# A change to a kernel

A Trainium2 kernel in Tile. Each change is traced through the code before it is run; then its result is given, and at the end why.

## The inputs

From the reference program:

~~~python
D_MODEL = 1024
BATCH = 1
SEQ = 1024
DEPTH = 1
CHUNK = 64
N_META = 16
HEAD_DIM = 64
H_FOX = 8
H_RWKV = 8
W_FOX = H_FOX * HEAD_DIM
W_RWKV = H_RWKV * HEAD_DIM
LORA_W = 64
LORA_A = 64
LORA_G = 128
N_RWKV_IN = 3 * W_RWKV + LORA_W + LORA_A + LORA_G
N_GATES = 2 * D_MODEL
N_IN = 3 * W_FOX + H_FOX + N_RWKV_IN + N_GATES
D_FF = 2816
CONV_W = 3
Q_BLOCK = 128
NORM_EPS = 1e-6
GN_EPS = HEAD_DIM * 1e-5
IN_SPLITS = (W_FOX, 2 * W_FOX, 3 * W_FOX, 3 * W_FOX + H_FOX, 3 * W_FOX + H_FOX + N_RWKV_IN)
RWKV_SPLITS = (W_RWKV, 2 * W_RWKV, 3 * W_RWKV, 3 * W_RWKV + LORA_W, 3 * W_RWKV + LORA_W + LORA_A)
kernel_name = 'hybrid_fox_rwkv7_streaming_block'
_first_inputs = setup_inputs
~~~

## The kernel

This version passes the check below. Parts that the changes do not touch are left out, as marked.

~~~python
import math
from contextlib import ExitStack, nullcontext
import concourse.bass as bass
import concourse.tile as tile
from concourse import mybir
# ... lines 6 to 11 stand in the diff
PSUM = bass.MemoryType.PSUM
DRAM = bass.MemoryType.DRAM
P = 128
D = 1024
KD = 8
SEQ = 1024
N_META = 16
L = 1040
NCH = 17
LP = NCH * 64
D_FF = 2816
NORM_EPS = 1e-6
GN_EPS = 64 * 1e-5
KAPPA = math.exp(-0.5)
NP_ = 4
T0 = 14
LT = L - T0
CW = [(14, 356), (356, 698), (698, 1040)]
CF = [(16, 356), (356, 698), (698, 1040)]
GS = [4, 4, 4, 4, 3, 3]
# ... lines 32 to 38 stand in the diff
                  ("k_k", 4), ("k_a", 4), ("r_k", 4), ("gn_w", 4), ("gn_b", 4), ("gate_b", 16),
                  ("conv", 132), ("f_b", 1)):
    _PCOLS[_name] = (_n, _w)
    _n += _w
NPAR = _n
class K:
    pass
def constants(S):
    nc, A, cp = S.nc, S.A, S.cp
    par = cp.tile([P, NPAR], F32, name="par")
    nc.sync.dma_start(out=par[:], in_=A["par"])
    S.par = lambda name, i=0: par[:, _PCOLS[name][0] + i:_PCOLS[name][0] + i + 1]
    S.pr = lambda name: par[:, _PCOLS[name][0]:_PCOLS[name][0] + _PCOLS[name][1]]
    S.ident = cp.tile([P, P], F32, name="ident")
# ... lines 53 to 62 stand in the diff
    def lin(src, n, a, b):
        t = cp.tile([P, n], F32, name="lin_" + src)
        nc.gpsimd.tensor_scalar(out=t[:], in0=S.pr(src), scalar1=a, scalar2=b, op0=ALU.mult, op1=ALU.add)
        return t
# ... lines 67 to 72 stand in the diff
    S.qg8 = lin("qg", 1, 0.125, 0.0)
    S.bo = cp.tile([P, P], F32, name="bo")
    nc.sync.dma_start(out=S.bo[:], in_=A["bo"])
    S.bo64 = cp.tile([P, P], F32, name="bo64")
    nc.gpsimd.tensor_scalar(out=S.bo64[:], in0=S.bo[:], scalar1=1.0 / 64, scalar2=0.0, op0=ALU.mult, op1=ALU.add)
    S.cmask = cp.tile([P, P], F32, name="cmask")
    nc.sync.dma_start(out=S.cmask[:], in_=A["cmask"])
    amf = S.wp.tile([P, P], F32, name="amf", tag="wf", bufs=3)
    nc.sync.dma_start(out=amf[:], in_=A["amask"])
    S.identb = cp.tile([P, P], BF16, name="identb")
    nc.gpsimd.tensor_copy(out=S.identb[:], in_=S.ident[:])
    S.amask = cp.tile([P, P], BF16, name="amaskb")
    nc.gpsimd.tensor_copy(out=S.amask[:], in_=amf[:])
def stage0(S, p0):
    nc, tc = S.nc, S.tc
    S.w0 = []
    S.xhi = {}
    S.xh = [S.xp.tile([P, L + 2], F32R, name="xh", tag="x") for _ in range(KD)]
    S.xl = [S.xp.tile([P, L + 2], F32R, name="xl", tag="x") for _ in range(KD)]
    for k in range(KD):
        nc.gpsimd.memset(S.xh[k][:, 0:2].bitcast(F32), 0.0)
        nc.gpsimd.memset(S.xl[k][:, 0:2].bitcast(F32), 0.0)
    U = lambda name: p0.tile([P, 390], F32, name=name, tag="u", bufs=NU)
    xs = []
    for c, (t0, t1) in enumerate(G):
        n = t1 - t0
        if c == 0:
            tl = [p0.tile([P, 2, 384], F32, name="xt", tag=("ar", "bk")[k % 2], bufs=2) for k in range(4)]
            for k in range(4):
                nc.sync.dma_start(out=tl[k][:, :, :n], in_=S.A["xT"][:, 2 * k:2 * k + 2, t0:t1])
            xs.append([tl[k // 2][:, k % 2] for k in range(KD)])
            constants(S)
        else:
            tl = [U("xt") for _ in range(KD)]
            for k in range(KD):
                nc.sync.dma_start(out=tl[k][:, :n], in_=S.A["xT"][:, k, t0:t1])
            xs.append(tl)
        S.w0.append(wload(S, S.A["w_rw"][c], KD) if c < 2 else wload(S, S.A["w_rw"][c], KD, S.gp, "g", 1, 2))
    constants2(S)
    def stats(c):
        n = G[c][1] - G[c][0]
        xt = xs[c]
        sq = []
        na = 2
        for k in range(KD):
            with tc.issue_after(S.xhi[k].ins) if c == 1 else nullcontext():
                sq.append(U("sq"))
                nc.scalar.activation(out=sq[k][:, :n], in_=xt[k][:, :n], func=AF.Square)
# ... lines 121 to 137 stand in the diff
        ps = pss[c]
        n = t1 - t0
        xt = xs[c]
        for k in range(KD):
            nc.vector.scalar_tensor_tensor(out=xt[k][:, :n], in0=xt[k][:, :n], scalar=S.par("norm_mix", k),
                                           in1=ps[:, :n], op0=ALU.mult, op1=ALU.mult)
            S.xhi[k] = nc.scalar.copy(out=S.xh[k][:, 2 + t0:2 + t1], in_=xt[k][:, :n])
            nc.gpsimd.tensor_tensor(out=S.xl[k][:, 2 + t0:2 + t1], in0=xt[k][:, :n],
                                    in1=S.xh[k][:, 2 + t0:2 + t1], op=ALU.subtract)
# ... lines 147 to 155 stand in the diff
        wf = pool.tile([P, 4, P], F32, name="wf", tag=tag + "f", bufs=fb)
        nc.sync.dma_start(out=wf[:, :n], in_=src[:, h:h + n])
        wh = pool.tile([P, 4, P], F32R, name="wh", tag=tag + "h", bufs=wb)
        wl = pool.tile([P, 4, P], F32R, name="wl", tag=tag + "l", bufs=wb)
        nc.scalar.copy(out=wh[:, :n], in_=wf[:, :n])
        nc.gpsimd.tensor_tensor(out=wl[:, :n], in0=wf[:, :n], in1=wh[:, :n], op=ALU.subtract)
        for k in range(n):
            res.append((wh[:, k], wl[:, k]))
    return res
def mm3(S, ps, w, x, first=True, last=True, mark=False):
    nc = S.nc
    n = len(w)
    for k in range(n):
        (wh, wl), (xh, xl) = w[k], x[k]
        nc.tensor.matmul(ps, lhsT=wh, rhs=xh, start=first and k == 0, stop=False)
        nc.tensor.matmul(ps, lhsT=wh, rhs=xl, start=False, stop=False)
        ins = nc.tensor.matmul(ps, lhsT=wl, rhs=xh, start=False, stop=last and k == n - 1)
    if mark:
        S.last_pe = ins
# ... lines 175 to 177 left out
    S.psb = {k: v.split() for k, v in use.items()}
    S.psn = {k: 0 for k in use}
    S.half = {}
# ... lines 181 to 183 left out
def psum(S, tag):
    slots = S.psb[tag]
    n = S.psn[tag] % len(slots)
    S.psn[tag] += 1
    t = slots[n]
    if n and slots[n - 1] == t:
        return S.half[tag][:, 512:1024]
    S.half[tag] = slot(S, t, tag)
    return S.half[tag][:, 0:512]
def split(S, pool, src, tag, shape, hi_eng=None, lo_eng=None, bufs=None):
# ... lines 194 to 196 left out
    nc.scalar.copy(out=h[:], in_=src)
    (lo_eng or nc.gpsimd).tensor_tensor(out=l[:], in0=src, in1=h[:], op=ALU.subtract)
    return h, l
def rw_tile(S, pool, mt, z, w, c):
    nc = S.nc
    mu, mu1 = S.par("mu", mt), S.mu1[:, mt:mt + 1]
    t0, t1 = G[c]
# ... lines 204 to 212 stand in the diff
    x = p1.tile([P, 32, 32], F32, name="x", bufs=1)
    nc.gpsimd.memset(x[32:64], 0.0)
    for f in range(2):
        ps = psum(S, "am")
        for t in range(16):
            for k in range(2):
                nc.tensor.matmul(ps[64 * k:64 * k + n, 32 * t:32 * t + 32], lhsT=at[:, :, 32 * k + 16 * f + t],
                                 rhs=S.ident[0:64, 32 * k:32 * k + 32], start=True, stop=True)
        for k in range(2):
            r = slice(64 * k, 64 * k + n)
# ... lines 223 to 225 left out
    tmp = p1.tile([P, 240], F32, name="xm", bufs=1)
# ... lines 227 to 232 left out
    for i, (t0, nt) in enumerate(((0, 11), (11, 11), (22, 10))):
        ps = psum(S, "am")
# ... lines 235 to 238 left out
        for k in range(2):
            r = slice(32 * k, 32 * k + 32)
            cp = nc.scalar.copy if (i + k) % 2 else nc.vector.tensor_copy
# ... lines 242 to 244 left out
    for f in range(2):
        ps = psum(S, "am")
        pv = ps.rearrange("p (h t) -> p h t", t=32)
        for j in range(16):
            nc.tensor.matmul(pv[32:64, j], lhsT=at[0:32, 16 * f + j, 32:64], rhs=hs[0:32, 16 * f + j], start=True, stop=True,
                             tile_position=(0, 32))
        nc.scalar.copy(out=hs[32:64, 16 * f:16 * f + 16], in_=pv[32:64])
    for f in range(2):
        ps = psum(S, "am")
        pv = ps.rearrange("p (h t) -> p h t", t=32)
        for j in range(16):
            nc.tensor.matmul(pv[0:32, j], lhsT=hs[32:64, 16 * f + j], rhs=at[32:64, 16 * f + j, 32:64], start=True, stop=True,
                             tile_position=(32, 0))
        nc.scalar.copy(out=at[0:32, 16 * f:16 * f + 16, 32:64], in_=pv[0:32])
    nc.sync.dma_start(out=S.t_d[p], in_=at[:])
def stage1(S):
# ... lines 261 to 271 stand in the diff
        def pads(*tiles):
            for t in tiles:
                nc.gpsimd.memset(t[:, 272:320], 0.0)
        for c in stage0(S, p1):
            t0, t1 = G[c]
            rw_tile(S, p1, 0, sg[:, t0:t1], S.w0[0], c)
            nc.scalar.activation(out=sg[:, t0:t1], in_=sg[:, t0:t1], func=AF.Tanh, scale=0.5)
# ... lines 279 to 311 stand in the diff
            nc.scalar.copy(out=g[:, :n], in_=ps[:, :n])
            nc.sync.dma_start(out=S.g_d[p, :, t0:t1], in_=g[:, :n])
            nc.gpsimd.tensor_scalar(out=sw[:, :n], in0=sw[:, :n], scalar1=0.5, scalar2=0.5, op0=ALU.mult, op1=ALU.add)
            if c == 2:
                pads(sw, tha)
            return sw, tha
        def unit(p, c, zk, zr, zv, sw, tha, at):
            pc = slice(p * P, (p + 1) * P)
            t0, t1 = G[c]
            n = t1 - t0
            nch = -(-n // 64)
            N = 64 * nch
            c0 = t0 // 64
            cs = U("cs")
            nc.vector.tensor_tensor_scan(out=cs[:, :N], data0=mask[:, :N], data1=sw[:, :N], initial=0.0, op0=ALU.mult, op1=ALU.add)
            kf = U("kf")
            nc.scalar.activation(out=kf[:, :N], in_=tha[:, :N], func=AF.Identity, scale=S.kah[:, p:p + 1], bias=S.kab[:, p:p + 1])
            nc.vector.tensor_tensor(out=kf[:, :N], in0=kf[:, :N], in1=zk[:, :N], op=ALU.mult)
            kk = U("kk")
            nc.scalar.activation(out=kk[:, :n], in_=zk[:, :n], func=AF.Square, scale=S.par("k_k", p))
            ex3 = U("ex")
# ... lines 333 to 360 stand in the diff
            nc.vector.scalar_tensor_tensor(out=kk[:, :N], in0=tha[:, :N], scalar=1.0, in1=kk[:, :N], op0=ALU.add, op1=ALU.mult)
            nc.vector.scalar_tensor_tensor(out=bk[:, :nch, 0:64], in0=v3(kk, nch), scalar=0.5, in1=v3(ei, nch), op0=ALU.mult, op1=ALU.mult)
            for b0 in range(0, nch, 3):
                nb = min(3, nch - b0)
                am = p1.tile([P, 3, 2, P], F32, name="am", bufs=2)
                for e in range(2):
                    r = slice(64 * e, 64 * e + 64)
                    ps = psum(S, "am")
                    for j in range(nb):
                        nc.tensor.matmul(ps[:, j * P:(j + 1) * P], lhsT=bk[r, b0 + j, :], rhs=ar[r, b0 + j, :], start=True, stop=True)
                    nc.vector.tensor_tensor(out=am[:, :nb, e], in0=ps[:, :nb * P].rearrange("p (c t) -> p c t", t=P),
                                            in1=S.cmask[:].unsqueeze(1).broadcast_to([P, nb, P]), op=ALU.mult)
                cc = c0 + b0
                nc.gpsimd.tensor_copy(out=at[:, 2 * cc:2 * (cc + nb)].rearrange("p (c e) t -> p c e t", e=2), in_=am[0:64, :nb, :, 0:64])
                nc.sync.dma_start(out=S.am_d[cc:cc + nb, :, 2 * p:2 * p + 2, :].rearrange("c s h t -> s c (h t)"),
                                  in_=am[:, :nb].rearrange("p c h t -> p c (h t)"))
            for b0 in range(0, nch, 3):
                ps = psum(S, "tp")
                nb = min(3, nch - b0)
# ... lines 380 to 385 left out
            rk = U("rk")
            nc.vector.scalar_tensor_tensor(out=rk[:, :n], in0=zr[:, :n], scalar=S.par("r_k", p), in1=kf[:, :n], op0=ALU.mult, op1=ALU.mult)
            ps = psum(S, "aux")
            nc.tensor.matmul(ps[:, :n], lhsT=S.bo[:], rhs=rk[:, :n], start=True, stop=True)
            bon = U("bon")
            nc.vector.tensor_tensor(out=bon[:, :n], in0=ps[:, :n], in1=zv[:, :n], op=ALU.mult)
            nc.sync.dma_start(out=S.bon_d[p, :, t0:t1], in_=bon[:, :n])
            ps = psum(S, "tp")
            nb = N // P
            for j in range(-(-N // P)):
                rows = min(P, N - j * P)
                nc.tensor.transpose(ps[:rows, j * P:(j + 1) * P], zv[:, j * P:j * P + rows], S.ident[:])
            vt = U("vt")
            nc.scalar.copy(out=vt[:, :nb * P], in_=ps[:, :nb * P])
            nc.sync.dma_start(out=S.v_d[t0:t0 + nb * P, pc].rearrange("(b q) t -> q b t", q=P),
                              in_=vt[:, :nb * P].rearrange("p (b t) -> p b t", t=P))
# ... lines 402 to 418 stand in the diff
    S.nc.gpsimd.memset(uv[0:64], 0.0)
    ar = S.rp.tile([P, 4, P], F32, name="ar", bufs=2)
    S.nc.sync.dma_start(out=ar[:], in_=S.ar_d[c])
    return uv, ar
def rw_am(S, c):
    am = S.rp.tile([P, 8, P], F32, name="am", bufs=2)
    S.nc.sync.dma_start(out=am[:], in_=S.am_d[c])
    tt = S.rp.tile([64, 8, 64], F32, name="tt", bufs=2)
    S.nc.sync.dma_start(out=tt[:].rearrange("s (p e) t -> s p (e t)", p=4),
                        in_=S.t_d[:, :, 2 * c:2 * c + 2, :].rearrange("p s e t -> s p (e t)"))
    return am, tt
def rw_bkt(S, c):
    bkt = S.rp.tile([P, 4, P], F32, name="bkt", bufs=2)
    S.nc.sync.dma_start(out=bkt[:], in_=S.bkt_d[c].rearrange("s (q k) -> s q k", k=P))
    return bkt
def rw_chain(S, c):
    nc, rp = S.nc, S.rp
    if c == 0:
        S.am, S.uv, S.bkt = rw_am(S, 0), rw_uv(S, 0), rw_bkt(S, 0)
    (am, tt), (uv, ar), bkt = S.am, S.uv, S.bkt
    if c < NCH - 1:
        S.am, S.uv = rw_am(S, c + 1), rw_uv(S, c + 1)
    z = S.z
    E = lambda h: slice(64 * (h % 2), 64 * (h % 2) + 64)
    ps = psum(S, "ch")
# ... lines 444 to 447 left out
        S.last_pe = nc.tensor.matmul(pv[:, h], lhsT=am[:, h, 0:64], rhs=uv[:, h, :], start=z is None, stop=True)
# ... lines 449 to 452 left out
    ps = psum(S, "ch")
    pu = ps[0:64].rearrange("p (h v) -> p h v", v=64)
    for h in range(8):
        S.last_pe = nc.tensor.matmul(pu[:, h], lhsT=tt[:, h, :], rhs=pt[:, h, :], start=True, stop=True)
# ... lines 457 to 460 left out
    if c < NCH - 1:
        ps = psum(S, "ch")
# ... lines 463 to 468 left out
        for e in range(2):
# ... lines 470 to 474 left out
            else:
                nc.vector.tensor_tensor(out=zn[r, e::2], in0=pz[r], in1=wcb, op=ALU.mult)
        fill(S, 1)
        yield 2.5
    ps = psum(S, "ch")
    py = ps[:, :256].rearrange("p (q t) -> p q t", t=64)
    for h in range(8):
        if z is not None:
            nc.tensor.matmul(py[E(h), h // 2, :], lhsT=z[:, h, :], rhs=ar[:, h // 2, 64:128], start=True, stop=False)
        nc.tensor.matmul(py[E(h), h // 2, :], lhsT=uv[:, h, :], rhs=am[:, h, 64:128], start=z is None, stop=True)
    yt = rp.tile([P, 4, 64], F32, name="yt", bufs=1)
    nc.scalar.copy(out=yt[:], in_=py)
    n = min(64, L - 64 * c)
    nc.sync.dma_start(out=S.y_d[:, :, 64 * c:64 * c + n].rearrange("q p t -> p q t"), in_=yt[:, :, :n])
    S.z = zn
    yield 2.5
def forget(S, ap):
# ... lines 492 to 498 stand in the diff
    n = 348
    T = lambda nm, tag: ap.tile([P, n], F32, name=nm, tag=tag, bufs=1)
    fl, l, e, cr = T("fl", "k20"), T("l", "k10"), T("e", "k21"), T("cr", "k11")
    for t in (fl, l, cr):
        nc.gpsimd.memset(t[:] if t is not cr else t[:, 0:2], 0.0)
    C = [(slice(32 * c, 32 * c + 8), t0, t1) for c, (t0, t1) in enumerate(CHA)]
    for r, t0, t1 in C:
        ps = psum(S, "mm")
        for k in range(KD):
            for x in (S.xh, S.xl):
                nc.tensor.matmul(ps[0:40, :t1 - t0], lhsT=w[:, k, 0:40], rhs=x[k][:, t0 + 2:t1 + 2],
                                 start=k == 0 and x is S.xh, stop=k == KD - 1 and x is S.xl)
        nc.scalar.activation(out=fl[r, :t1 - t0], in_=ps[0:8, :t1 - t0], func=AF.Identity, bias=S.par("f_b")[0:8])
        nc.scalar.copy(out=l[r, :t1 - t0], in_=ps[32:40, :t1 - t0])
    nc.vector.tensor_tensor(out=fl[:], in0=fl[:], in1=l[:], op=ALU.add)
    w = T("w", "avt")
# ... lines 515 to 517 left out
    nc.scalar.activation(out=l[:], in_=w[:], func=AF.Ln)
    nc.vector.scalar_tensor_tensor(out=e[:], in0=w[:], scalar=-1.0, in1=e[:], op0=ALU.add, op1=ALU.subtract)
    nc.vector.reciprocal(out=w[:], in_=w[:])
    nc.vector.tensor_tensor(out=e[:], in0=e[:], in1=w[:], op=ALU.mult)
# ... lines 522 to 524 left out
    nc.vector.tensor_tensor_scan(out=e[:], data0=w[:], data1=l[:], initial=0.0, op0=ALU.mult, op1=ALU.add)
# ... lines 526 to 528 left out
    nc.vector.tensor_scalar(out=e[:], in0=e[:], scalar1=cr[:, 0:1], scalar2=cr[:, 1:2], op0=ALU.add, op1=ALU.add)
    nc.vector.tensor_scalar(out=e[:], in0=e[:], scalar1=-1.0, scalar2=None, op0=ALU.mult)
    fh = ap.tile([P, n], F32R, name="fh", tag="k11", bufs=1)
    nc.scalar.copy(out=fh[:], in_=e[:])
    nc.vector.tensor_tensor(out=l[:], in0=e[:], in1=fh[:], op=ALU.subtract)
# ... lines 534 to 545 stand in the diff
    mm3(S, ps[:, :n], w, xwin(S, t0 + 2, n), mark=True)
    fill(S, 1)
    raw = ap.tile([P, 348], F32, name="raw", bufs=2)
    nc.scalar.copy(out=raw[:, :n], in_=ps[:, :n])
# ... lines 550 to 562 stand in the diff
    wv = wload(S, S.A["w_qkv"][3 * p + 2], KD)
    vt = ap.tile([P, 9, P], F32, name="avt", bufs=1)
    for b0, (t0, t1) in zip((0, 3, 6), CV):
        ps = psum(S, "mm")
# ... lines 567 to 570 left out
        ps = psum(S, "t")
        for j in range(3):
            rows = min(P, t1 - t0 - j * P)
            nc.tensor.transpose(ps[:rows, j * P:(j + 1) * P], v[:, j * P:j * P + rows], S.ident[:])
        nb = 3 if rows == P else 2
        nc.vector.tensor_copy(out=vt[:, b0:b0 + nb], in_=ps[:, :nb * P].rearrange("p (b t) -> p b t", t=P))
        if nb < 3:
            nc.vector.tensor_copy(out=vt[:rows, b0 + nb], in_=ps[:rows, nb * P:(nb + 1) * P])
        yield 4.0
    wk = wload(S, S.A["w_qkv"][3 * p + 1], KD)
    k1 = [ap.tile([P, L], F32R, name=f"k1{e}", bufs=1) for e in range(2)]
    k2 = [ap.tile([66, L], F32R, name=f"k2{e}", bufs=1) for e in range(2)]
    for e in range(2):
# ... lines 584 to 590 stand in the diff
            nc.vector.tensor_copy(out=k1[e][o, t0:t1], in_=k1[e][r, t0:t1])
            nc.gpsimd.tensor_tensor(out=k2[e][0:64, t0:t1], in0=kn[r, :n], in1=k1[e][r, t0:t1], op=ALU.subtract)
        yield 4.2
    wq = wload(S, S.A["w_qkv"][3 * p], KD)
# ... lines 595 to 601 stand in the diff
            r = slice(64 * e, 64 * e + 64)
            nc.scalar.copy(out=q2[e][0:64, :n], in_=qn[r, :n])
            nc.vector.tensor_copy(out=q1[e][0:64, :n], in_=q2[e][0:64, :n])
            if e == 0:
                nc.gpsimd.tensor_tensor(out=q1[e][64:128, :n], in0=qn[r, :n], in1=q2[e][0:64, :n], op=ALU.subtract)
            else:
                nc.scalar.copy(out=q1[e][64:128, :n], in_=qn[r, :n])
                nc.gpsimd.tensor_tensor(out=q1[e][64:128, :n], in0=qn[r, :n], in1=q1[e][64:128, :n], op=ALU.subtract)
        return q1, q2
    order = (2, 1, 0) if p == NP_ - 1 else (0, 1, 2)
    qs = queries(order[0])
    yield 4.2
    for i, ch in enumerate(order):
        t0, t1 = CHA[ch]
        nxt = None
        if i < 2:
            nxt = queries(order[i + 1])
            yield 4.2
        of = ap.tile([P, 348], F32, name="of", bufs=2)
# ... lines 621 to 624 left out
def q_block(S, ap, b, t0, q1, q2, k1, k2, vt, of):
    nc = S.nc
    q0 = b * 116
    W = min(q0 + 116, L)
# ... lines 629 to 639 left out
    nm = ap.tile([P, 2], F32, name="nm", bufs=2)
# ... lines 641 to 652 left out
        for i, (ps, a, z) in enumerate(out):
# ... lines 654 to 663 left out
        for i, (ps, a, z) in enumerate(out):
# ... lines 665 to 672 left out
        nc.vector.reciprocal(out=linv[:nq], in_=mx[:nq, :, 0])
    else:
        nc.vector.reciprocal(out=linv[:nq], in_=ls[:nq, :, 0])
# ... lines 676 to 680 left out
    for i, (a, z, _) in enumerate(pieces):
        if i == npc - 1:
            z = W
        for g0 in range(a, z, 256):
            rows = [min(P, z - k) for k in range(g0, min(g0 + 256, z), P)]
            ps = psum(S, "t")
            for j, r in enumerate(rows):
                for e in range(2):
                    k = g0 - a + j * P
                    S.last_pe = nc.tensor.transpose(ps[:r, (2 * j + e) * 116:(2 * j + e) * 116 + nq], pb[e][i][:nq, k:k + r], S.ident[:nq, :nq])
# ... lines 691 to 693 left out
            cp = nc.vector.tensor_copy if S.ev % 2 else nc.scalar.copy
            full = sum(r == P for r in rows)
            pv = ps[:, :464].rearrange("p (b t) -> p b t", t=116)
            if full:
                cp(out=pt[:, :2 * full, :nq], in_=pv[:, :2 * full, :nq])
            if full < len(rows):
                cp(out=pt[:rows[-1], 2 * full:2 * full + 2, :nq], in_=pv[:rows[-1], 2 * full:2 * full + 2, :nq])
            for j, r in enumerate(rows):
                kb = g0 // P + j
                for e in range(2):
# ... lines 704 to 710 stand in the diff
def merge_streams(streams):
    st = [list(x) for x in streams]
    now = 0.0
    while st:
        i = min(range(len(st)), key=lambda i: st[i][0])
        try:
            st[i][0] += st[i][1] * next(st[i][2])
        except StopIteration:
            st.pop(i)
            continue
        t = min(x[0] for x in st)
        if t > now:
            yield t - now
            now = t
def gates(S):
    nc = S.nc
    for m in range(16):
        w = wload(S, S.A["w_gate"][m], KD) if m < 4 else wload(S, S.A["w_gate"][m], KD, S.gp, "g", 1, 2)
        for t0, t1 in CW:
            ps = psum(S, "gate")
            x = xwin(S, t0 + 2, 342)
            for k in range(KD):
                with S.tc.issue_after(S.last_pe.ins):
                    mm3(S, ps[:, :342], w[k:k + 1], x[k:k + 1], first=k == 0, last=k == KD - 1)
# ... lines 735 to 741 stand in the diff
    S.fl += n * 1.1
    while S.fl >= 1:
        S.fl -= 1
        next(S.gates, None)
def group_norm(S, op):
    nc = S.nc
    T = lambda name, bufs=1: op.tile([P, 342], F32, name=name, tag=name, bufs=bufs)
    for p in range(NP_):
        for t0, t1 in CW:
            o0, o1 = t0 - T0, t1 - T0
            y, bon, g = T("y", 2), T("bon", 2), T("g", 2)
# ... lines 753 to 755 left out
            ps = psum(S, "gn")
            nc.tensor.matmul(ps[:, :342], lhsT=S.bo64[:], rhs=y[:], start=True, stop=True)
            nc.vector.tensor_tensor(out=y[:], in0=y[:], in1=ps[:, :342], op=ALU.subtract)
# ... lines 759 to 770 stand in the diff
            nc.scalar.copy(out=S.orw[p][0][:, o0:o1], in_=y[:])
            nc.gpsimd.tensor_tensor(out=S.orw[p][1][:, o0:o1], in0=y[:], in1=S.orw[p][0][:, o0:o1], op=ALU.subtract)
            yield 5.0
# ... lines 774 to 780 stand in the diff
        with tc.tile_pool(name="r", bufs=1, side="right") as rp:
            S.rp = rp
            S.zb = [rp.tile([P, 8, 64], F32, name=f"zb{i}") for i in range(2)]
            for t in S.zb:
                nc.gpsimd.memset(t[:], 0.0)
            for c in range(NCH):
                yield from rw_chain(S, c)
        S.op = tc.tile_pool(name="o", bufs=1, side="right")
        op = S.op.__enter__()
        S.orw = [[op.tile([P, LT], F32R, name="orw", tag="orw", bufs=8) for _ in range(2)] for _ in range(4)]
# ... lines 791 to 794 left out
        S.q2 = [[ap.tile([66, 348], F32R, name=f"q2{i}{e}") for e in range(2)] for i in range(2)]
# ... lines 796 to 800 left out
    with tc.tile_pool(name="a", bufs=1) as ap:
        for _ in merge_streams([(0.0, 1.0, att(ap)), (0.0, 1.15, rwkv())]):
            pass
    for _ in S.gates:
        pass
def stage3(S):
    nc, tc = S.nc, S.tc
    banks(S, mm="f 0 1 2 3 4")
    with tc.tile_pool(name="of", bufs=1) as op:
        T = lambda name, bufs=1: op.tile([P, 342], F32, name=name, tag=name, bufs=bufs)
        ofox = [[op.tile([P, LT], F32R, name="ofx", tag="ofx", bufs=8) for _ in range(2)] for _ in range(4)]
        for t0, t1 in CW[::-1]:
            for p in range(NP_):
                o0, o1 = t0 - T0, t1 - T0
                y = T("y", 4)
# ... lines 816 to 819 left out
        S.mg = []
        for m in range(KD):
            h = S.xp.tile([P, LT], F32R, name="mh", tag="x")
            l = S.xp.tile([P, LT], F32R, name="ml", tag="x")
            wb = {br: wload(S, S.A["w_br"][8 * br + m], 4) for br in (1, 0)}
            sgs = {}
            for br, c in ([(1, 0), (1, 1), (1, 2), (0, 2), (0, 1), (0, 0)] if m == 0
                          else [(br, c) for c in range(3) for br in (1, 0)]):
                t0, t1 = CW[c]
                o = slice(t0 - T0, t1 - T0)
# ... lines 830 to 836 stand in the diff
                                               op0=ALU.add, op1=ALU.mult)
                if br == 0:
                    mf = sgs[1, c]
                    nc.vector.tensor_tensor(out=mf[:], in0=mf[:], in1=sg[:], op=ALU.add)
                    nc.scalar.activation(out=h[:, o], in_=mf[:], func=AF.Copy, scale=0.5)
                    nc.vector.scalar_tensor_tensor(out=l[:, o], in0=mf[:], scalar=0.5, in1=h[:, o], op0=ALU.mult, op1=ALU.subtract)
            S.mg.append((h, l))
    S.op.__exit__(None, None, None)
def stage4(S):
    nc, tc = S.nc, S.tc
    banks(S, mm="f 0 1 2 3", st="4 5 6")
    S.h2 = [S.mp.tile([P, LT], F32, name="h2", tag="h", bufs=8) for _ in range(KD)]
    S.x2 = [[S.mp.tile([P, LT], F32R, name="x2", tag="x2", bufs=16) for _ in range(2)] for _ in range(KD)]
    with tc.tile_pool(name="p4", bufs=1) as p4:
# ... lines 851 to 863 stand in the diff
        for cs in ((0, 1), (2,)):
            acc = {}
            for m in range(KD):
                w = wload(S, S.A["w_out"][m], KD)
                for c in cs:
                    t0, t1 = CW[c]
                    s = slice(t0 - T0, t1 - T0)
                    xt = p4.tile([P, 342], F32, name="xt", bufs=3)
                    nc.sync.dma_start(out=xt[:], in_=S.A["xT"][:, m, t0:t1])
                    ps = psum(S, "mm")
                    mm3(S, ps[:, :342], w, [(a[:, s], b[:, s]) for a, b in S.mg])
                    nc.vector.tensor_tensor(out=S.h2[m][:, s], in0=ps[:, :342], in1=xt[:], op=ALU.add)
                    sq = p4.tile([P, 342], F32, name="sq", bufs=2) if m else None
                    if m == 0:
                        sq = acc[c] = p4.tile([P, 342], F32, name="acc", bufs=2)
                    nc.scalar.activation(out=sq[:], in_=S.h2[m][:, s], func=AF.Square)
                    if m:
# ... lines 881 to 887 stand in the diff
    banks(S, mm="f 0 1 2 3", dn="4 5 6")
    with tc.tile_pool(name="p5", bufs=1) as p5:
        def conv(w, mt, a, z, name):
            n = z - a
            c0 = a - 2 - T0
            ps = psum(S, "mm")
            mm3(S, ps[:, :n + 2], w, [(h[:, c0:c0 + n + 2], l[:, c0:c0 + n + 2]) for h, l in S.x2])
            cw = lambda j: S.par("conv", 44 * j + mt)
            t = p5.tile([P, 344], F32, name=name, bufs=2)
            nc.scalar.activation(out=t[:, :n], in_=ps[:, 0:n], func=AF.Identity, scale=cw(0))
            nc.vector.scalar_tensor_tensor(out=t[:, :n], in0=ps[:, 1:1 + n], scalar=cw(1), in1=t[:, :n], op0=ALU.mult, op1=ALU.add)
            nc.vector.scalar_tensor_tensor(out=t[:, :n], in0=ps[:, 2:2 + n], scalar=cw(2), in1=t[:, :n], op0=ALU.mult, op1=ALU.add)
            return t
        def up(kt):
            wg = wload(S, S.A["w_up"][kt], KD)
            wv = wload(S, S.A["w_up"][22 + kt], KD)
            gh = S.xp.tile([P, SEQ], F32R, name="gh", tag="x")
# ... lines 905 to 927 left out
        kt = 0
        for gi, n in enumerate(GS):
            gs = []
            for i in range(n):
                gs.append(up(kt))
                kt += 1
                if i == 0 and pend is not None:
# ... lines 935 to 937 left out
def build(tc, A, outs):
    S = K()
    S.nc = nc = tc.nc
    S.tc, S.A = tc, A
    S.fl = 0.0
# ... lines 943 to 949 stand in the diff
        S.am_d = dp.tile([NCH, P, 8, P], F32, name="am_d")
        S.bkt_d = dp.tile([NCH, P, 512], F32, name="bkt_d")
        S.v_d = dp.tile([LP, 512], F32, name="v_d")
        S.g_d = dp.tile([4, P, L], F32, name="g_d")
        S.bon_d = dp.tile([4, P, L], F32, name="bon_d")
        S.t_d = dp.tile([4, 64, 2 * NCH, 64], F32, name="t_d")
        S.y_d = dp.tile([4, P, L], F32, name="y_d")
        S.sg_d = dp.tile([16, P, LT], F32, name="sg_d")
        S.f_d = dp.tile([8, 2, L], F32, name="f_d")
        S.of_d = dp.tile([4, P, L], F32, name="of_d")
# ... lines 960 to 972 stand in the diff
        stage4(S)
        stage5(S)
def layout(inp):
# ... lines 976 to 979 left out
    o["xT"] = np.ascontiguousarray(h.T.reshape(KD, P, L).transpose(1, 0, 2))
# ... lines 981 to 985 left out
    mu = g["rwkv_shift_mu"][0]
    order = [slice(1664, 1792), slice(1536, 1664)]
# ... lines 988 to 990 left out
    par = np.zeros((P, NPAR), np.float32)
# ... lines 992 to 1000 left out
    for nm, key in (("w0", "rwkv_w0"), ("a0", "rwkv_a0"), ("k_k", "rwkv_k_k"), ("k_a", "rwkv_k_a"),
                    ("gn_w", "rwkv_gn_w"), ("gn_b", "rwkv_gn_b"), ("gate_b", "gate_bias")):
# ... lines 1003 to 1010 left out
    bo = np.zeros((P, P), np.float32)
# ... lines 1012 to 1046 left out
~~~

## The check

Each version is built for the chip and then run in the instruction-level simulator with its race detector on. The run must end, and the outputs must be finite and agree with the reference within bounds. A version can fail by a data race, a semaphore race, a deadlock, NaN or inf, wrong values, a read of memory that it has not written, or a refusal by the build. The simulator fills memory that was never written with NaN and refuses most reads of bytes that still belong to an earlier tile. Tile gives a tile its slot at its first write; tiles of one tag take their slots in the order in which the code first writes them, while other ready work may be reordered; a deadlock over slots is found when the kernel is built.

## Change 1, to the kernel above

~~~diff
--- before.py
+++ after.py
@@ -6,6 +6,7 @@
 F32 = mybir.dt.float32
 F32R = mybir.dt.float32r
 BF16 = mybir.dt.bfloat16
+I32 = mybir.dt.int32
 AF = mybir.ActivationFunctionType
 ALU = mybir.AluOpType
 AX = mybir.AxisListType
@@ -32,7 +33,8 @@
 CHA = [(0, 348), (348, 696), (696, 1040)]
 CV = [(0, 384), (384, 768), (768, 1040)]
 G = [(0, 384), (384, 768), (768, 1040)]
-NU = 28
+NU = 15
+NZ = 10
 _PCOLS = {}
 _n = 0
 for _name, _w in (("norm_mix", 8), ("norm_ffn", 8), ("mu", 14), ("qg", 1), ("kg", 1), ("w0", 4), ("a0", 4),
@@ -53,10 +55,6 @@
     nc.sync.dma_start(out=S.ident[:], in_=A["ident"])
     S.ones = cp.tile([P, P], F32, name="ones")
     nc.vector.memset(S.ones[:], 1.0 / D)
-    S.eps = cp.tile([P, 1], F32, name="eps")
-    nc.vector.memset(S.eps[:], NORM_EPS)
-    S.geps = cp.tile([P, 1], F32, name="geps")
-    nc.vector.memset(S.geps[:], GN_EPS)
     S.wc = cp.tile([P, NCH, 4], F32, name="wc")
 def constants2(S):
     nc, A, cp = S.nc, S.A, S.cp
@@ -67,6 +65,7 @@
     S.mu1 = lin("mu", 14, -1.0, 1.0)
     S.w0h = lin("w0", 4, 0.5, 0.0)
     S.a0h = lin("a0", 4, 0.5, 0.0)
+    S.gbh = lin("gate_b", 16, 0.5, 0.0)
     S.kah = lin("k_a", 4, 0.5, 0.0)
     S.kab = cp.tile([P, 4], F32, name="kab")
     nc.gpsimd.tensor_scalar(out=S.kab[:], in0=S.pr("k_a"), scalar1=-0.5, scalar2=1.0, op0=ALU.mult, op1=ALU.add)
@@ -121,17 +120,7 @@
                 if k >= na:
                     nc.vector.tensor_tensor(out=sq[k % na][:, :n], in0=sq[k % na][:, :n], in1=sq[k][:, :n], op=ALU.add)
         ps = psum(S, "aux")
-        blk = [(a, min(P, n - a)) for a in range(0, n, P)]
-        for j, (a, m) in enumerate(blk):
-            for k in range(na):
-                nc.tensor.matmul(ps[:m, j:j + 1], lhsT=sq[k][:, a:a + m], rhs=S.ones[:, 0:1], start=k == 0, stop=k == na - 1)
-        r = p0.tile([P, 3], F32, name="r", bufs=2)
-        for j, m in ((slice(0, 2), P), (slice(2, 3), blk[2][1])):
-            nc.scalar.activation(out=r[:m, j], in_=ps[:m, j], func=AF.Sqrt, bias=S.eps[:m])
-            nc.vector.reciprocal(out=r[:m, j], in_=r[:m, j])
-        ps = psum(S, "tp")
-        for j, (a, m) in enumerate(blk):
-            nc.tensor.matmul(ps[:, a:a + m], lhsT=r[:m, j:j + 1].broadcast_to([m, P]), rhs=S.ident[:m, :m], start=True, stop=True)
+        rsqrt_rows(S, p0, ps, sq[:na], n, S.ones[:, 0:1], 1, eps=NORM_EPS)
         return ps
     pss = [stats(0)]
     for c, (t0, t1) in enumerate(G):
@@ -147,9 +136,10 @@
         if c == 0:
             pss += [stats(1), stats(2)]
         yield c
-def wload(S, src, kt, pool=None, tag="w", fb=3, wb=4):
+def wload(S, src, kt, pool=None, tag="w", fb=3, wb=None):
     nc = S.nc
     pool = pool or S.wp
+    wb = wb or S.wb
     res = []
     for h in range(0, kt, 4):
         n = min(4, kt - h)
@@ -204,9 +194,8 @@
     n = t1 - t0
     ps = psum(S, "mm")
     mm3(S, ps[:, :n + 2], w, xwin(S, t0, n + 2), mark=True)
-    t = pool.tile([P, 384], F32, name="zt", bufs=2)
-    nc.scalar.activation(out=t[:, :n], in_=ps[:, 2:2 + n], func=AF.Identity, scale=mu1)
-    nc.vector.scalar_tensor_tensor(out=z, in0=ps[:, 1:1 + n], scalar=mu, in1=t[:, :n], op0=ALU.mult, op1=ALU.add)
+    nc.scalar.activation(out=z, in_=ps[:, 2:2 + n], func=AF.Identity, scale=mu1)
+    nc.vector.scalar_tensor_tensor(out=z, in0=ps[:, 1:1 + n], scalar=mu, in1=z, op0=ALU.mult, op1=ALU.add)
 def solve(S, p1, p, at):
     nc = S.nc
     n = 2 * NCH
@@ -261,11 +250,12 @@
     nc, tc = S.nc, S.tc
     with tc.tile_pool(name="p1", bufs=1) as p1:
         U = lambda name: p1.tile([P, 390], F32, name=name, tag="u", bufs=NU)
+        Z = lambda name: p1.tile([P, 384], F32, name=name, tag="z", bufs=NZ)
         v3 = lambda t, nc_: t[:, :64 * nc_].rearrange("p (c t) -> p c t", t=64)
         mask = p1.tile([P, 384], BF16, name="smask")
         nc.gpsimd.memset(mask[:], 1.0)
         nc.gpsimd.memset(mask[:].rearrange("p (c t) -> p c t", t=64)[:, :, 0:1], 0.0)
-        tc.keep_in_program_order(nc.scalar.preload_act_table_set("sqrt_and_others"))
+        tc.keep_in_program_order(nc.scalar.preload_act_table_set("exp_and_others"))
         sg = p1.tile([P, L], F32, name="sgt")
         wa = p1.tile([P, L], F32, name="wa")
         zk0 = []
@@ -279,33 +269,34 @@
             nc.gpsimd.tensor_scalar(out=sg[:, t0:t1], in0=sg[:, t0:t1], scalar1=0.5, scalar2=0.5, op0=ALU.mult, op1=ALU.add)
             rw_tile(S, p1, 1, wa[:, t0:t1], S.w0[1], c)
             nc.scalar.activation(out=wa[0:64, t0:t1], in_=wa[0:64, t0:t1], func=AF.Tanh)
-            zk0.append(U("zk"))
+            zk0.append(Z("zk"))
             rw_tile(S, p1, 2, zk0[c][:, :t1 - t0], S.w0[2], c)
         pads(zk0[2])
         lup, gup = [p1.tile([P, 512], F32, name=n) for n in ("lup", "gup")]
         nc.sync.dma_start(out=lup[:], in_=S.A["lup"])
         nc.sync.dma_start(out=gup[:], in_=S.A["gup"])
-        def proj(p, i):
-            w = wload(S, S.A["w_rw"][2 + 3 * p + i], KD)
-            z = []
-            for c, (t0, t1) in enumerate(G):
-                z.append(U(("zk", "zr", "zv")[i]))
-                rw_tile(S, p1, 2 + 3 * p + i, z[c][:, :t1 - t0], w, c)
-            pads(z[2])
+        def proj(p, c):
+            t0, t1 = G[c]
+            if c == 0:
+                S.wz = [wload(S, S.A["w_rw"][2 + 3 * p + i], KD) for i in range(1 if p == 0 else 0, 3)]
+            z = [zk0[c]] if p == 0 else []
+            for i in range(len(z), 3):
+                z.append(Z(("zk", "zr", "zv")[i]))
+                rw_tile(S, p1, 2 + 3 * p + i, z[i][:, :t1 - t0], S.wz[i - (p == 0)], c)
+            if c == 2:
+                pads(*z[p == 0:])
             return z
         def lora(p, c):
             pc = slice(p * P, (p + 1) * P)
             t0, t1 = G[c]
             n = t1 - t0
-            sw, tha = U("sw"), U("tha")
+            sw, tha = Z("sw"), Z("tha")
             ps = psum(S, "aux")
             nc.tensor.matmul(ps[:, :n], lhsT=lup[0:64, pc], rhs=wa[0:64, t0:t1], start=True, stop=True)
-            with tc.issue_after(S.last_exp.ins) if p else nullcontext():
-                nc.scalar.activation(out=sw[:, :n], in_=ps[:, :n], func=AF.Tanh, scale=0.5, bias=S.w0h[:, p:p + 1])
+            nc.scalar.activation(out=sw[:, :n], in_=ps[:, :n], func=AF.Tanh, scale=0.5, bias=S.w0h[:, p:p + 1])
             ps = psum(S, "aux")
             nc.tensor.matmul(ps[:, :n], lhsT=lup[64:128, pc], rhs=wa[64:128, t0:t1], start=True, stop=True)
-            with tc.issue_after(S.last_exp.ins) if p else nullcontext():
-                S.th = nc.scalar.activation(out=tha[:, :n], in_=ps[:, :n], func=AF.Tanh, scale=0.5, bias=S.a0h[:, p:p + 1])
+            nc.scalar.activation(out=tha[:, :n], in_=ps[:, :n], func=AF.Tanh, scale=0.5, bias=S.a0h[:, p:p + 1])
             ps = psum(S, "aux")
             nc.tensor.matmul(ps[:, :n], lhsT=gup[:, pc], rhs=sg[:, t0:t1], start=True, stop=True)
             g = U("g")
@@ -333,28 +324,19 @@
             ex = ex3[:, :65 * nch].rearrange("p (c t) -> p c t", t=65)
             ei = U("ei")
             nc.gpsimd.memset(ex[:, :, 0:1], 1.0)
-            with tc.issue_after(S.ld.ins):
-                nc.scalar.activation(out=ex[:, :, 1:65], in_=v3(cs, nch), func=AF.Exp, scale=-KAPPA)
-                nc.scalar.activation(out=ei[:, :N], in_=cs[:, :N], func=AF.Exp, scale=KAPPA)
+            nc.scalar.activation(out=ex[:, :, 1:65], in_=v3(cs, nch), func=AF.Exp, scale=-KAPPA)
+            nc.scalar.activation(out=ei[:, :N], in_=cs[:, :N], func=AF.Exp, scale=KAPPA)
             nc.gpsimd.tensor_copy(out=S.wc[:, c0:c0 + nch, p:p + 1], in_=ex[:, :, 64:65])
             ar = p1.tile([P, 6, P], F32, name="ar", bufs=2)
             bk = p1.tile([P, 6, P], F32, name="bk", bufs=2)
-            ps = psum(S, "aux")
-            nc.tensor.matmul(ps[:, :n], lhsT=S.bo[:], rhs=kk[:, :n], start=True, stop=True)
-            inv = U("inv")
-            tn = U("tn")
-            ss = U("ss")
-            nc.vector.tensor_scalar(out=ss[:, :n], in0=ps[:, :n], scalar1=1e-24, scalar2=None, op0=ALU.max)
-            with tc.issue_after(S.ld.ins):
-                nc.scalar.activation(out=inv[:, :n], in_=ss[:, :n], func=AF.Ln)
-                S.last_exp = nc.scalar.activation(out=inv[:, :n], in_=inv[:, :n], func=AF.Exp, scale=-0.5)
-            newton_rsqrt(nc, inv[:, :n], ss[:, :n], 0.0, tn[:, :n])
-            if c == 2:
-                nc.gpsimd.memset(inv[:, n:N], 1.0)
+            inv = psum(S, "aux")
+            rsqrt_rows(S, p1, inv, [kk], n, S.bo[:, 0:P:64], 2, floor=1e-24)
             nc.gpsimd.tensor_tensor(out=ar[:, :nch, 64:128], in0=v3(zr, nch), in1=ex[:, :, 1:65], op=ALU.mult)
             nc.vector.tensor_tensor(out=bk[:, :nch, 64:128], in0=v3(kf, nch), in1=v3(ei, nch), op=ALU.mult)
             kk = U("kk")
-            nc.vector.scalar_tensor_tensor(out=kk[:, :N], in0=zk[:, :N], scalar=S.par("k_k", p), in1=inv[:, :N], op0=ALU.mult, op1=ALU.mult)
+            if n < N:
+                nc.gpsimd.memset(kk[:, n:N], 0.0)
+            nc.vector.scalar_tensor_tensor(out=kk[:, :n], in0=zk[:, :n], scalar=S.par("k_k", p), in1=inv[:, :n], op0=ALU.mult, op1=ALU.mult)
             nc.vector.scalar_tensor_tensor(out=ar[:, :nch, 0:64], in0=v3(kk, nch), scalar=-1.0, in1=ex[:, :, 0:64],
                                            op0=ALU.mult, op1=ALU.mult)
             nc.sync.dma_start(out=S.ar_d[c0:c0 + nch, :, p, :].rearrange("c q t -> q c t"), in_=ar[:, :nch])
@@ -402,17 +384,21 @@
             if rows < P:
                 nc.scalar.copy(out=vt[:rows, nb * P:(nb + 1) * P], in_=ps[:rows, nb * P:(nb + 1) * P])
                 nc.sync.dma_start(out=S.v_d[t0 + nb * P:t0 + N, pc], in_=vt[:rows, nb * P:(nb + 1) * P])
-        for p in range(NP_):
-            zk = proj(p, 0) if p else zk0
-            zr = proj(p, 1)
-            lo = [lora(p, c) for c in range(3)]
-            with tc.issue_after(S.th.ins):
-                S.ld = nc.scalar.preload_act_table_set("natural_log_exp_and_others")
-            zv = proj(p, 2)
-            at = p1.tile([64, 2 * NCH, 64], F32, name="at", bufs=2)
-            for c in range(3):
-                unit(p, c, zk[c], zr[c], zv[c], *lo[c], at)
-            solve(S, p1, p, at)
+        steps = [(p, c) for p in range(NP_) for c in range(3)]
+        def ahead(p, c):
+            return proj(p, c), lora(p, c)
+        ats = {}
+        nxt = ahead(0, 0)
+        for i, (p, c) in enumerate(steps):
+            (z, lo) = nxt
+            if c == 0:
+                ats[p] = p1.tile([64, 2 * NCH, 64], F32, name="at", bufs=2)
+            unit(p, c, *z, *lo, ats[p])
+            if c == 0 and p:
+                solve(S, p1, p - 1, ats[p - 1])
+            if i + 1 < len(steps):
+                nxt = ahead(*steps[i + 1])
+        solve(S, p1, NP_ - 1, ats[NP_ - 1])
 def rw_uv(S, c):
     uv = S.rp.tile([P, 8, 64], F32, name="uv", bufs=2)
     S.nc.sync.dma_start(out=uv[64:128], in_=S.v_d[64 * c:64 * c + 64].rearrange("t (h v) -> t h v", v=64))
@@ -492,7 +478,7 @@
     nc = S.nc
     wf = S.wp.tile([P, 8, 8], F32, name="wfg", tag="wf", bufs=3)
     nc.sync.dma_start(out=wf[:], in_=S.A["w_f"])
-    w = S.wp.tile([P, 8, 64], F32R, name="wfh", tag="wh", bufs=4)
+    w = S.wp.tile([P, 8, 64], F32R, name="wfh", tag="wh", bufs=S.wb)
     nc.gpsimd.memset(w[:].bitcast(F32), 0.0)
     nc.scalar.copy(out=w[:, :, 0:8], in_=wf[:])
     nc.gpsimd.tensor_tensor(out=w[:, :, 32:40], in0=wf[:], in1=w[:, :, 0:8], op=ALU.subtract)
@@ -534,12 +520,34 @@
     for i, t in enumerate((fh[:].bitcast(F32), l[:])):
         for r, t0, t1 in C:
             nc.sync.dma_start(out=S.f_d[:, i, t0:t1], in_=t[r, :t1 - t0])
-def newton_rsqrt(nc, r, v, eps, tmp):
-    nc.vector.tensor_tensor(out=tmp, in0=r, in1=r, op=ALU.mult)
-    nc.vector.scalar_tensor_tensor(out=tmp, in0=v, scalar=eps, in1=tmp, op0=ALU.add, op1=ALU.mult)
-    nc.vector.tensor_scalar(out=tmp, in0=tmp, scalar1=-0.5, scalar2=1.5, op0=ALU.mult, op1=ALU.add)
-    nc.vector.tensor_tensor(out=r, in0=r, in1=tmp, op=ALU.mult)
-def qk_chunk(S, ap, w, gain, t0, t1, newton):
+def rsqrt_rows(S, pool, ps, sq, n, ind, w, eps=None, floor=None):
+    nc = S.nc
+    nb = -(-n // P)
+    while n % nb:
+        nb += 1
+    m = n // nb
+    o = 496
+    for j in range(nb):
+        for i, q in enumerate(sq):
+            nc.tensor.matmul(ps[:m, o + w * j:o + w * j + w], lhsT=q[:, j * m:j * m + m], rhs=ind, start=i == 0, stop=i == len(sq) - 1)
+    W = w * nb
+    vt, yt, tt = [pool.tile([P, 8], F32, name=nm, bufs=2) for nm in ("rv", "ry", "rt")]
+    v, y, t = vt[:m, :W], yt[:m, :W], tt[:m, :W]
+    if eps is not None:
+        nc.vector.tensor_scalar(out=v, in0=ps[:m, o:o + W], scalar1=eps, scalar2=None, op0=ALU.add)
+    else:
+        nc.vector.tensor_scalar(out=v, in0=ps[:m, o:o + W], scalar1=floor, scalar2=None, op0=ALU.max)
+    nc.vector.tensor_scalar(out=y.bitcast(I32), in0=v.bitcast(I32), scalar1=-0.5, scalar2=1597463007.0, op0=ALU.mult, op1=ALU.add)
+    for _ in range(4):
+        nc.vector.tensor_tensor(out=t, in0=v, in1=y, op=ALU.mult)
+        nc.vector.scalar_tensor_tensor(out=t, in0=t, scalar=-0.5, in1=y, op0=ALU.mult, op1=ALU.mult)
+        nc.vector.scalar_tensor_tensor(out=y, in0=t, scalar=1.5, in1=y, op0=ALU.add, op1=ALU.mult)
+    for j in range(nb):
+        for i in range(w):
+            r = P // w
+            l = yt[:m, w * j + i:w * j + i + 1].broadcast_to([m, r])
+            nc.tensor.matmul(ps[i * r:(i + 1) * r, j * m:(j + 1) * m], lhsT=l, rhs=S.ident[:m, :m], start=True, stop=True)
+def qk_chunk(S, ap, w, gain, t0, t1):
     nc = S.nc
     n = t1 - t0
     ps = psum(S, "mm")
@@ -550,13 +558,8 @@
     sq = ap.tile([P, 348], F32, name="sq", bufs=1)
     nc.scalar.activation(out=sq[:, :n], in_=ps[:, :n], func=AF.Square)
     pm = psum(S, "o")
-    nc.tensor.matmul(pm[:, :n], lhsT=S.bo64[:], rhs=sq[:, :n], start=True, stop=True)
-    r = ap.tile([P, 348], F32, name="rq", bufs=1)
-    nc.scalar.activation(out=r[:, :n], in_=pm[:, :n], func=AF.Ln, bias=S.eps[:])
-    nc.scalar.activation(out=r[:, :n], in_=r[:, :n], func=AF.Exp, scale=-0.5)
-    if newton:
-        newton_rsqrt(nc, r[:, :n], pm[:, :n], NORM_EPS, ap.tile([P, 348], F32, name="rq2", tag="sq", bufs=1)[:, :n])
-    nc.vector.scalar_tensor_tensor(out=raw[:, :n], in0=raw[:, :n], scalar=gain, in1=r[:, :n], op0=ALU.mult, op1=ALU.mult)
+    rsqrt_rows(S, ap, pm, [sq], n, S.bo64[:, 0:P:64], 2, eps=NORM_EPS)
+    nc.vector.scalar_tensor_tensor(out=raw[:, :n], in0=raw[:, :n], scalar=gain, in1=pm[:, :n], op0=ALU.mult, op1=ALU.mult)
     return raw
 def attention(S, ap, p):
     nc = S.nc
@@ -584,7 +587,7 @@
         nc.gpsimd.dma_start(out=k2[e][64:66, :], in_=S.f_d[2 * p + e])
     for t0, t1 in CHA:
         n = t1 - t0
-        kn = qk_chunk(S, ap, wk, S.par("kg"), t0, t1, True)
+        kn = qk_chunk(S, ap, wk, S.par("kg"), t0, t1)
         for e in range(2):
             r, o = slice(64 * e, 64 * e + 64), slice(64 - 64 * e, 128 - 64 * e)
             nc.scalar.copy(out=k1[e][r, t0:t1], in_=kn[r, :n])
@@ -595,7 +598,7 @@
     def queries(ch):
         t0, t1 = CHA[ch]
         n = t1 - t0
-        qn = qk_chunk(S, ap, wq, S.qg8[:], t0, t1, False)
+        qn = qk_chunk(S, ap, wq, S.qg8[:], t0, t1)
         q1 = [ap.tile([P, 348], F32R, name=f"q1{e}", bufs=2) for e in range(2)]
         q2 = [S.q2[(3 * p + ch) % 2][e] for e in range(2)]
         for e in range(2):
@@ -704,7 +707,7 @@
                     S.last_pe = nc.tensor.matmul(po[64 * e:64 * e + 64, :nq], lhsT=vt[:r, kb, 64 * e:64 * e + 64],
                                      rhs=pt[:r, 2 * j + e, :nq], start=kb == 0, stop=kb == last)
             yield 1.0
-    lb = ap.tile([P, 116], F32, name="lb", tag="rq", bufs=1)
+    lb = ap.tile([P, 116], F32, name="lb", bufs=1)
     nc.scalar.copy(out=lb[:, :nq], in_=po[:, 128:128 + nq])
     nc.vector.tensor_tensor(out=of[:, qs], in0=po[:, :nq], in1=lb[:, :nq], op=ALU.mult)
     yield 0.3
@@ -735,7 +738,7 @@
                 if k < KD - 1:
                     yield
             sg = S.gp.tile([P, 342], F32, name="sg", bufs=1)
-            nc.scalar.activation(out=sg[:], in_=ps[:, :342], func=AF.Identity, bias=S.par("gate_b", m))
+            nc.scalar.activation(out=sg[:], in_=ps[:, :342], func=AF.Tanh, scale=0.5, bias=S.gbh[:, m:m + 1])
             nc.sync.dma_start(out=S.sg_d[m, :, t0 - T0:t1 - T0], in_=sg[:])
             yield
 def fill(S, n):
@@ -759,12 +762,8 @@
             sq = T("sq", 2)
             nc.scalar.activation(out=sq[:], in_=y[:], func=AF.Square)
             ps = psum(S, "gn")
-            nc.tensor.matmul(ps[:, :342], lhsT=S.bo64[:], rhs=sq[:], start=True, stop=True)
-            r = T("r", 2)
-            nc.scalar.activation(out=r[:], in_=ps[:, :342], func=AF.Ln, bias=S.geps[:])
-            nc.scalar.activation(out=r[:], in_=r[:], func=AF.Exp, scale=-0.5)
-            newton_rsqrt(nc, r[:], ps[:, :342], GN_EPS, sq[:])
-            nc.vector.tensor_tensor(out=y[:], in0=y[:], in1=r[:], op=ALU.mult)
+            rsqrt_rows(S, op, ps, [sq], 342, S.bo64[:, 0:P:64], 2, eps=GN_EPS)
+            nc.vector.tensor_tensor(out=y[:], in0=y[:], in1=ps[:, :342], op=ALU.mult)
             nc.scalar.activation(out=y[:], in_=y[:], func=AF.Identity, scale=S.par("gn_w", p), bias=S.par("gn_b", p))
             nc.gpsimd.tensor_tensor(out=y[:], in0=y[:], in1=bon[:], op=ALU.add)
             nc.vector.tensor_tensor(out=y[:], in0=y[:], in1=g[:], op=ALU.mult)
@@ -774,7 +773,6 @@
 def stage2(S):
     nc, tc = S.nc, S.tc
     banks(S, mm="S M", t="t", o="o", rp="rc", ch="rc", gn="rc", gate="f")
-    tc.keep_in_program_order(nc.scalar.preload_act_table_set("natural_log_exp_and_others"))
     S.z = None
     S.ev = 0
     def rwkv():
@@ -830,7 +828,6 @@
                 ot = (ofox, S.orw)[br]
                 sg = sgs[br, c] = T("sg", 12)
                 nc.sync.dma_start(out=sg[:], in_=S.sg_d[8 * br + m, :, o])
-                nc.scalar.activation(out=sg[:], in_=sg[:], func=AF.Tanh, scale=0.5)
                 ps = psum(S, "mm")
                 mm3(S, ps[:, :342], wb[br], [(ot[k][0][:, o], ot[k][1][:, o]) for k in range(4)])
                 nc.vector.scalar_tensor_tensor(out=sg[:], in0=sg[:], scalar=1.0, in1=ps[:, :342],
@@ -851,13 +848,9 @@
         def norm(c, st):
             t0, t1 = CW[c]
             s = slice(t0 - T0, t1 - T0)
-            r = p4.tile([P, 342], F32, name="r", bufs=2)
-            nc.scalar.activation(out=r[:], in_=st[:, :342], func=AF.Ln, bias=S.eps[:])
-            nc.scalar.activation(out=r[:], in_=r[:], func=AF.Exp, scale=-0.5)
-            newton_rsqrt(nc, r[:], st[:, :342], NORM_EPS, p4.tile([P, 342], F32, name="r2", bufs=2)[:])
             for m in range(KD):
                 x = p4.tile([P, 342], F32, name="x", bufs=3)
-                nc.vector.scalar_tensor_tensor(out=x[:], in0=S.h2[m][:, s], scalar=S.par("norm_ffn", m), in1=r[:], op0=ALU.mult, op1=ALU.mult)
+                nc.vector.scalar_tensor_tensor(out=x[:], in0=S.h2[m][:, s], scalar=S.par("norm_ffn", m), in1=st[:, :342], op0=ALU.mult, op1=ALU.mult)
                 h, l = S.x2[m]
                 nc.scalar.copy(out=h[:, s], in_=x[:])
                 (nc.gpsimd if m in (3, 7) else nc.vector).tensor_tensor(out=l[:, s], in0=x[:], in1=h[:, s], op=ALU.subtract)
@@ -881,7 +874,7 @@
                         nc.vector.tensor_tensor(out=acc[c][:], in0=acc[c][:], in1=sq[:], op=ALU.add)
             for c in cs:
                 st = psum(S, "st")
-                nc.tensor.matmul(st[:, :342], lhsT=S.ones[:], rhs=acc[c][:], start=True, stop=True)
+                rsqrt_rows(S, p4, st, [acc[c][:]], 342, S.ones[:, 0:1], 1, eps=NORM_EPS)
                 norm(c, st)
 def stage5(S):
     nc, tc = S.nc, S.tc
@@ -943,7 +936,6 @@
     with ExitStack() as ctx:
         cp = ctx.enter_context(tc.tile_pool(name="cst", bufs=1))
         dp = ctx.enter_context(tc.tile_pool(name="dram", bufs=1, space=DRAM))
-        S.wp = ctx.enter_context(tc.tile_pool(name="w", bufs=1))
         S.xp = ctx.enter_context(tc.tile_pool(name="x", bufs=16))
         S.cp = cp
         S.ar_d = dp.tile([NCH, P, 4, P], F32, name="ar_d")
@@ -960,13 +952,16 @@
         S.pf = ctx.enter_context(tc.tile_pool(name="psf", bufs=1, space=PSUM))
         S.outT = outs
         with tc.tile_pool(name="gp", bufs=1) as S.gp:
-            with tc.tile_pool(name="ps1", bufs=1, space=PSUM) as S.pp:
+            S.wb = 6
+            with tc.tile_pool(name="w1", bufs=1) as S.wp, tc.tile_pool(name="ps1", bufs=1, space=PSUM) as S.pp:
                 banks(S, mm="0 1 2", aux="3 4", am="5 6", tp="5 6", gate="f")
                 S.gates = gates(S)
                 stage1(S)
                 fill(S, 84)
-            with tc.tile_pool(name="ps2", bufs=1, space=PSUM) as S.pp:
+            S.wb = 4
+            with tc.tile_pool(name="w2", bufs=1) as S.wp, tc.tile_pool(name="ps2", bufs=1, space=PSUM) as S.pp:
                 stage2(S)
+        S.wp = ctx.enter_context(tc.tile_pool(name="w3", bufs=1))
         S.pp = ctx.enter_context(tc.tile_pool(name="ps", bufs=1, space=PSUM))
         stage3(S)
         S.mp = ctx.enter_context(tc.tile_pool(name="mf", bufs=1))
~~~

### Trace

1. The hunks in order.
 - `I32` is added. `NU` goes from 28 to 15, and `NZ = 10` is new (tags "u" and "z" of pool p1).
 - `S.eps` and `S.geps` go away; `S.gbh` arrives, [P, 16].
 - `stats`: the Sqrt path is replaced by `rsqrt_rows` in the "aux" bank, which is now the returned tile.
 - `wload`: `wb` defaults to `S.wb`.
 - `rw_tile`: z is written directly and the `zt` tile goes.
 - `stage1`: tag "z" tiles; `proj` and `lora` work per chunk; `solve` comes one step late; table preloads and `issue_after` go.
 - `unit`: `inv` is now PSUM, and `kk` gets a tail memset.
 - `forget`: `bufs=S.wb`.
 - `rsqrt_rows` replaces `newton_rsqrt`, and is used in `qk_chunk`, `group_norm` and stage 4.
 - `lb` loses tag "rq".
 - The gate tanh moves to `gates`.
 - `build`: pool "w" becomes w1, w2 and w3, with `S.wb` 6 then 4.

2. Shapes in `rsqrt_rows`. n = 384 gives nb 3, m 128. n = 272: 272 % 3 = 2, so nb 4, m 68. n = 348 gives 3 and 116. n = 344: 344 % 3 = 2, so 4 and 86. n = 342 gives 3 and 114. W is at most 2 × 4 = 8, so columns 496 to 503 hold sums, inside the 512 columns of `return S.half[tag][:, 0:512]`. Broadcast results end at column 384, so they miss the sums.

3. Do the groups in one bank spoil each other? The loop has j outside and i inside, so a group finishes before the next `start=True`. The Trainium skill's PSUM page states that the start flag clears bits, not data, over bank × quadrant; finished columns keep their sums. The broadcast matmuls are each a complete group. For w = 2 the outputs start at partitions 0 and 64, with 64 columns of lhsT each, both legal column positions. Closed.

4. Is the value right? With v in fp32, `y.bitcast(I32)` receives -0.5·bits + 1597463007, computed in fp32. The Vector page says integer operands are exact only below 2^24, so near 10^9 the rounding is about 64 units, a tiny relative error in the seed. Each round forms t = -0.5·v·y², then y = (t + 1.5)·y. A 3.4 percent seed error falls to about 1.7e-3, 5e-6, then rounding level. The floor 1e-24 gives y near 1e12, finite. Closed.

5. PSUM operands: `in1=inv[:, :n]`, `in1=pm[:, :n]`, `in1=ps[:, :342]` and `in1=st[:, :342]` each sit beside an SBUF in0. That is one PSUM tensor input per Vector instruction, which the PSUM page allows. `rw_tile` reads PSUM and z, also one.

6. The "aux" ring in stage 0 is "3 4". `stats(0)` takes 3, `stats(1)` takes 4, `stats(2)` takes 3 after the c = 0 body has read its tile. `rw_tile` uses "mm". The first `lora` takes 4, after c = 1 has been consumed. No cycle.

7. Tag "u" in stage 0, now 15 slots. `U = lambda name: p0.tile([P, 390], F32, name=name, tag="u", bufs=NU)`, and p0 is p1. First trip, c = 0: the tiles use tags "ar" and "bk", none from "u". Middle trip, c = 1: `tl = [U("xt") for _ in range(KD)]`, 8 tiles, each first written by its `dma_start`; slots taken 1 to 8. Last trip, c = 2: 8 more; seven fit, slots 9 to 15. The sixteenth, `xs[2][7]`, finds none free.

8. Can a slot be freed for it? Each of the first fifteen is read by `nc.scalar.activation(out=sq[k][:, :n], in_=xt[k][:, :n], func=AF.Square)` in `stats(1)` or `stats(2)`, and later by the c = 1 or c = 2 body (`scalar_tensor_tensor`, `S.xhi[k]` copy, subtract). Those Squares write `sq.append(U("sq"))`, also tag "u". In code order the first `sq` of `stats(0)` is tile 17, whose first write comes after tile 16's. So tile 16 waits for one of these fifteen to be released, that release waits for `stats(1)` or `stats(2)`, and both need slots of "u" that follow tile 16.

9. Could reordering help? If an `sq` were let ahead of tile 16, the fifteen slots would still hold xt tiles, and none is releasable before an `sq` tile of its own chunk exists. First writes inside one tag keep code order in any case. With the old 28 the count was 16 xt plus 8 squares = 24, which fits. With 15 even the xt tiles alone do not. The cycle is certain.

10. Tag "z", 10 slots: `zk0` takes 3, `ahead(0, 0)` adds zr, zv, sw, tha for 7. `unit(0, 0)` then releases 5, leaving 2; `ahead(0, 1)` adds 4. For p > 0, `ahead` adds 5 after the previous unit released its 5. No excess. Tails: at c = 2, N is 320 and n is 272; `pads` fills 272 to 320 in zk, zr, zv, sw and tha, and `kk` gets its memset. Closed.

11. Weight slots: for p > 0 `S.wz` holds three loads of two halves, 6 wh and 6 wl, equal to `S.wb = 6`. The next p's loads are written after `proj(p, 2)` is traced. Closed.

12. The w1 pool's lifetime against the gates. `fill(S, 84)` adds 92.4, so 92 `next` calls. Each m has 3 chunks of 7 + 1 yields, 24 in all; m = 3 starts at call 73 and ends at 96. For m < 4 the weights come from `S.wp`, here w1. After call 92, four steps of m = 3 remain and are traced in stage 2, after w1 is closed. Those matmuls read w1 tiles whose space w2 may cover. This is a second fault: how the builder reports such a read is not shown, and it could also close a cycle through the release.

13. Space: "u" falls by 13 × 1568 = 20384 bytes, "z" adds 15360, `zt` gives back 3072, and w1 adds 4 × 2048 = 8192. The net is +96 bytes, plus about a hundred for small tiles. The full total cannot be formed from the printed lines.

14. Weighing. The arithmetic, PSUM use and the new "z" ring hold. The slot cycle over "u" in stage 0 is met in the first stage on every schedule and is found when the kernel is built. The late w1 reads come later in the program, and their form is less certain. The forecast is a deadlock over slots.

Verdict before the run: it deadlocks (chance of passing: 3 in 100).

### Result

The version deadlocked.

~~~text
DeadlockException: Deadlock detected!
Tile x_2444 (needed by I-2445, InstMemset from kernel.py::203) is waiting for a slot of tag 'x' (without tag= or offset=, a tile's tag is its name) of pool 'p1' (bufs=1); all of that tag's slots are held by x_1511.
Tile xt_189 (needed by I-197, InstDMACopy from kernel.py::107) is waiting for a slot of tag 'u' of pool 'p1' (bufs=15); all of that tag's slots are held by xt_154, xt_155, xt_156, xt_157, xt_158, xt_159, xt_160, xt_161, xt_182, xt_183, xt_184, xt_185, xt_186, xt_187, xt_188.
Tile wh_732 (needed by I-734, InstTensorCopy from kernel.py::150) is waiting for a slot of tag 'wh' (without tag= or offset=, a tile's tag is its name) of pool 'w1' (bufs=6); all of that tag's slots are held by wh_144, wh_150, wh_172, wh_178, wh_720, wh_726.
Tile wf_5006 (needed by I-5007, InstDMACopy from kernel.py::147) is waiting for a slot of tag 'gf' of pool 'gp' (bufs=1); all of that tag's slots are held by wf_5000.
Tile wf_1278 (needed by I-1279, InstDMACopy from kernel.py::147) is waiting for a slot of tag 'wf' (without tag= or offset=, a tile's tag is its name) of pool 'w1' (bufs=3); all of that tag's slots are held by wf_1272, wf_730, wf_736.
Tile wh_5002 (needed by I-5004, InstTensorCopy from kernel.py::150) is waiting for a slot of tag 'gh' of pool 'gp' (bufs=2); all of that tag's slots are held by wh_200, wh_206.
If the tiles on a line above must be live at the same time, raise bufs= for their tag or give some of them another tag.
  line 1037, in kernel: with _tile.TileContext(nc, schedule_with_timeline_sim=True) as tc:
~~~

## Trying a fix

Steps 7 to 9 found it: `xt_189` is the sixteenth `xt`; the fifteen named holders, `xt_154` to `xt_188`, fill tag "u". Idle "z" slots can carry chunk 1. Step 12's fault, masked here, is mended too: gate row 3 must draw weights from `gp`, which outlives w1.

~~~diff
--- before.py
+++ after.py
@@ -103,5 +103,5 @@
             constants(S)
         else:
-            tl = [U("xt") for _ in range(KD)]
+            tl = [U("xt") if c == 2 else p0.tile([P, 384], F32, name="xt", tag="z", bufs=NZ) for _ in range(KD)]
             for k in range(KD):
                 nc.sync.dma_start(out=tl[k][:, :n], in_=S.A["xT"][:, k, t0:t1])
@@ -729,5 +729,5 @@
     nc = S.nc
     for m in range(16):
-        w = wload(S, S.A["w_gate"][m], KD) if m < 4 else wload(S, S.A["w_gate"][m], KD, S.gp, "g", 1, 2)
+        w = wload(S, S.A["w_gate"][m], KD) if m < 3 else wload(S, S.A["w_gate"][m], KD, S.gp, "g", 1, 2)
         for t0, t1 in CW:
             ps = psum(S, "gate")
~~~

Tag "z" holds 8 `xt` plus two `zk0` tiles; the third follows releases by chunk 1's body. Tag "u" needs 8 `xt`, two accumulators and one square, 11 of 15. No bytes are added. Rows 0 to 2 of the gates end at call 72, inside w1. What remains open is the unprinted space total and `rsqrt_rows`, whose numerics and integer seed no completed run has yet tested. Chance of passing: 77 in 100.

The patched version passed the check.

The run confirms that both edits together build, end and agree with the reference; it was not run on a chip. The "z" edit cures the slot cycle and leaves `NU = 15`. In exchange, the third `zk0` tile waits for an `xt` of chunk 1. The `m < 3` hunk was not tested alone, so step 12's fault is not proven. `fill(S, 88)` would also end row 3 inside w1.

## Why change 1 failed

The deciding rule, that tiles of one tag are first written in code order, comes from the check's text: no square can take a slot of "u" ahead of a prefetched tile. `NU = 28` protected the same lines before, with room for both prefetched chunks and eight squares. The other waits printed are likely consequences. No program was produced.

The trace in hindsight. Steps 7 to 9 decided it and hold. Step 1 is wrong in one detail without weight here: not every table preload of `stage1` goes, for the first stays and now names "exp_and_others". Step 12's second fault was not run by itself. Its count holds: 84 × 1.1 = 92.4, 24 calls per m, m = 3 on calls 73 to 96, four left after w1 closes. The patched version lacks it, since `if m < 3` moves m = 3's weights to `S.gp`. Step 12 rests on no left-out line of stage 1 calling `fill`, and it leaves the form of that failure open. The patched version's pass in the simulator supports the `rsqrt_rows` and PSUM closures of steps 2 to 6, and the "z" closure of step 10 even with eight `xt` tiles added to that tag in stage 0. It also settles, for the simulator's build, the space total that step 13 could not form.

To carry over. When a change lowers `bufs` of a shared tag, recount every stage using it: the tiles that the code first writes in one run before any of them can be released, plus those later tiles of the same tag that must be held at the same time as all of them, must fit.
